# Causal masking of the attention scores moved from TensorE mask matmuls to VectorE adds in PSUM, with the mask constants and semaphore counts adjusted

A Trainium2 kernel in raw Bass, reviewed for correctness before it was run.

## The reference

~~~python
import math
import jax, jax.numpy as jnp
from jax import lax
import numpy as np
D_MODEL = 2048
BATCH = 1
SEQ = 256
DEPTH = 2
D_MIX = D_MODEL
ATTN_WIDTH = D_MIX // 2
ATTN_HEAD_DIM = 128
ATTN_HEADS = ATTN_WIDTH // ATTN_HEAD_DIM
ROPE_DIM = ATTN_HEAD_DIM // 4
ROPE_THETA = 500000.0
MOBA_BLOCK = 256
MOBA_TOPK = 3
Q_CHUNK = 16
SSD_WIDTH = D_MIX - ATTN_WIDTH
SSD_HEAD_DIM = 64
SSD_HEADS = SSD_WIDTH // SSD_HEAD_DIM
SSD_GROUPS = 2
SSD_STATE = 128
SSD_CONV = 4
SSD_CHUNK = 128
CONV_DIM = SSD_WIDTH + 2 * SSD_GROUPS * SSD_STATE
IN_DIM = 3 * ATTN_WIDTH + SSD_WIDTH + CONV_DIM + SSD_HEADS
D_FF = 4 * D_MODEL
NORM_EPS = 1e-6
kernel_name = "hymba_moba_ssd_sandwich_trunk"
def rms_norm(x, gain):
    xf = x.astype(jnp.float32)
    inv = lax.rsqrt(jnp.mean(xf * xf, axis=-1, keepdims=True) + NORM_EPS)
    return (xf * inv).astype(x.dtype) * gain
def partial_rope(t, positions):
    half = ROPE_DIM // 2
    inv_freq = ROPE_THETA ** (-jnp.arange(half, dtype=jnp.float32) / half)
    ang = positions.astype(jnp.float32)[:, None, :, None] * inv_freq
    cos, sin = jnp.cos(ang), jnp.sin(ang)
    x1 = t[..., :half]
    x2 = t[..., half:ROPE_DIM]
    rot = jnp.concatenate([x1 * cos - x2 * sin, x2 * cos + x1 * sin], axis=-1).astype(t.dtype)
    return jnp.concatenate([rot, t[..., ROPE_DIM:]], axis=-1)
def moba_attention(q, k, v, positions):
    B_, H, S, Dh = q.shape
    n_blocks = -(-S // MOBA_BLOCK)
    pad = n_blocks * MOBA_BLOCK - S
    q = partial_rope(q, positions) * (Dh ** -0.5)
    k = partial_rope(k, positions)
    kb = jnp.pad(k, ((0, 0), (0, 0), (0, pad), (0, 0))).reshape(B_, H, n_blocks, MOBA_BLOCK, Dh)
    vb = jnp.pad(v, ((0, 0), (0, 0), (0, pad), (0, 0))).reshape(B_, H, n_blocks, MOBA_BLOCK, Dh)
    k_mean = jnp.mean(kb.astype(jnp.float32), axis=3)
    gate = jnp.einsum('bhsd,bhnd->bhsn', q.astype(jnp.float32), k_mean)
    q_block = jnp.arange(S) // MOBA_BLOCK
    past = jnp.arange(n_blocks)[None, :] < q_block[:, None]
    gate = jnp.where(past, gate, -jnp.inf)
    k_sel = min(MOBA_TOPK, n_blocks)
    _, idx = lax.top_k(gate, k_sel)
    valid = idx < q_block[None, None, :, None]
    n_chunks = S // Q_CHUNK
    q_c = q.reshape(B_, H, n_chunks, Q_CHUNK, Dh).transpose(2, 0, 1, 3, 4)
    idx_c = idx.reshape(B_, H, n_chunks, Q_CHUNK, k_sel).transpose(2, 0, 1, 3, 4)
    val_c = valid.reshape(B_, H, n_chunks, Q_CHUNK, k_sel).transpose(2, 0, 1, 3, 4)
    starts = jnp.arange(n_chunks, dtype=jnp.int32) * Q_CHUNK
    b_ix = jnp.arange(B_)[:, None, None, None]
    h_ix = jnp.arange(H)[None, :, None, None]
    key_off = jnp.arange(MOBA_BLOCK)
    def attend_chunk(args):
        qc, ic, vc, start = args
        own = start // MOBA_BLOCK
        k_g = kb[b_ix, h_ix, ic]
        v_g = vb[b_ix, h_ix, ic]
        k_own = lax.dynamic_index_in_dim(kb, own, axis=2, keepdims=False)
        v_own = lax.dynamic_index_in_dim(vb, own, axis=2, keepdims=False)
        s_sel = jnp.einsum('bhqd,bhqjkd->bhqjk', qc, k_g).astype(jnp.float32)
        s_sel = jnp.where(vc[..., None], s_sel, -jnp.inf).reshape(B_, H, Q_CHUNK, k_sel * MOBA_BLOCK)
        s_own = jnp.einsum('bhqd,bhkd->bhqk', qc, k_own).astype(jnp.float32)
        q_pos = start + jnp.arange(Q_CHUNK)
        k_pos = own * MOBA_BLOCK + key_off
        s_own = jnp.where(k_pos[None, :] <= q_pos[:, None], s_own, -jnp.inf)
        p = jax.nn.softmax(jnp.concatenate([s_sel, s_own], axis=-1), axis=-1).astype(v.dtype)
        p_sel = p[..., :k_sel * MOBA_BLOCK].reshape(B_, H, Q_CHUNK, k_sel, MOBA_BLOCK)
        p_own = p[..., k_sel * MOBA_BLOCK:]
        return (jnp.einsum('bhqjk,bhqjkd->bhqd', p_sel, v_g)
                + jnp.einsum('bhqk,bhkd->bhqd', p_own, v_own))
    out = lax.map(attend_chunk, (q_c, idx_c, val_c, starts))
    return out.transpose(1, 2, 0, 3, 4).reshape(B_, H, S, Dh)
def causal_depthwise_conv(x, w, b):
    K, C = w.shape
    out = lax.conv_general_dilated(x, w[:, None, :], window_strides=(1,), padding=[(K - 1, 0)],
                                   dimension_numbers=('NWC', 'WIO', 'NWC'), feature_group_count=C)
    return out + b
def segsum(x):
    T = x.shape[-1]
    xr = jnp.broadcast_to(x[..., :, None], x.shape + (T,))
    xr = jnp.where(jnp.tril(jnp.ones((T, T), dtype=bool), -1), xr, 0.0)
    cs = jnp.cumsum(xr, axis=-2)
    return jnp.where(jnp.tril(jnp.ones((T, T), dtype=bool)), cs, -jnp.inf)
def ssd_scan(x, a_dt, Bm, Cm):
    B_, S, H, P = x.shape
    G, N = Bm.shape[2], Bm.shape[3]
    E = H // G
    L = SSD_CHUNK
    nc = S // L
    xc = x.reshape(B_, nc, L, G, E, P)
    Bc = Bm.reshape(B_, nc, L, G, N)
    Cc = Cm.reshape(B_, nc, L, G, N)
    a = a_dt.reshape(B_, nc, L, G, E).transpose(0, 3, 4, 1, 2)
    a_cs = jnp.cumsum(a, axis=-1)
    decay_in = jnp.exp(segsum(a)).astype(x.dtype)
    cb = jnp.einsum('bclgn,bcsgn->bcgls', Cc, Bc)
    y_diag = jnp.einsum('bcgls,bgecls,bcsgep->bclgep', cb, decay_in, xc)
    decay_to_end = jnp.exp(a_cs[..., -1:] - a_cs).astype(x.dtype)
    chunk_states = jnp.einsum('bclgn,bgecl,bclgep->bcgepn', Bc, decay_to_end, xc)
    chunk_decay = jnp.exp(a_cs[..., -1]).astype(x.dtype)
    def step(state, inp):
        dec, new = inp
        return state * dec[..., None, None] + new, state
    init = jnp.zeros((B_, G, E, P, N), x.dtype)
    _, prev = lax.scan(step, init, (chunk_decay.transpose(3, 0, 1, 2),
                                    chunk_states.transpose(1, 0, 2, 3, 4, 5)))
    prev = prev.transpose(1, 0, 2, 3, 4, 5)
    y_off = jnp.einsum('bclgn,bcgepn,bgecl->bclgep', Cc, prev, jnp.exp(a_cs).astype(x.dtype))
    return (y_diag + y_off).reshape(B_, S, H, P)
def hybrid_mixer(h, positions, w_in, conv_w, conv_b, dt_bias, a_log, d_skip,
                 attn_out_norm, ssd_out_norm, w_out):
    B_, S, _ = h.shape
    proj = h @ w_in
    o1 = ATTN_WIDTH
    o2 = 2 * ATTN_WIDTH
    o3 = 3 * ATTN_WIDTH
    o4 = o3 + SSD_WIDTH
    o5 = o4 + CONV_DIM
    q, k, v, z, xbc, dt = jnp.split(proj, [o1, o2, o3, o4, o5], axis=-1)
    def heads(t):
        return t.reshape(B_, S, ATTN_HEADS, ATTN_HEAD_DIM).transpose(0, 2, 1, 3)
    attn = moba_attention(heads(q), heads(k), heads(v), positions)
    attn = attn.transpose(0, 2, 1, 3).reshape(B_, S, ATTN_WIDTH)
    attn = rms_norm(attn, attn_out_norm)
    xbc = jax.nn.silu(causal_depthwise_conv(xbc, conv_w, conv_b))
    xs, Bm, Cm = jnp.split(xbc, [SSD_WIDTH, SSD_WIDTH + SSD_GROUPS * SSD_STATE], axis=-1)
    dt = jax.nn.softplus(dt.astype(jnp.float32) + dt_bias.astype(jnp.float32))
    a = -jnp.exp(a_log.astype(jnp.float32))
    xh = xs.reshape(B_, S, SSD_HEADS, SSD_HEAD_DIM)
    y = ssd_scan(xh * dt[..., None].astype(xh.dtype), dt * a,
                 Bm.reshape(B_, S, SSD_GROUPS, SSD_STATE), Cm.reshape(B_, S, SSD_GROUPS, SSD_STATE))
    y = y + d_skip[:, None] * xh
    y = y.reshape(B_, S, SSD_WIDTH) * jax.nn.silu(z)
    y = rms_norm(y.reshape(B_, S, SSD_GROUPS, SSD_WIDTH // SSD_GROUPS),
                 ssd_out_norm.reshape(SSD_GROUPS, SSD_WIDTH // SSD_GROUPS)).reshape(B_, S, SSD_WIDTH)
    mix = jnp.concatenate([attn, y], axis=-1)
    return mix @ w_out
def setup_inputs(seed: int = 0) -> dict:
    key = jax.random.key(seed)
    ks = jax.random.split(key, 18)
    f32 = jnp.float32
    def normal(k, shape, scale):
        return jax.random.normal(k, shape, f32) * scale
    def gain(k, shape):
        return 1.0 + 0.05 * jax.random.normal(k, shape, f32)
    x = jax.random.normal(ks[0], (BATCH, SEQ, D_MODEL), f32)
    offset = jax.random.randint(ks[1], (BATCH, 1), 0, 4096, dtype=jnp.int32)
    positions = offset + jnp.arange(SEQ, dtype=jnp.int32)[None, :]
    dt_init = jnp.exp(jax.random.uniform(ks[9], (DEPTH, SSD_HEADS), f32,
                                         math.log(1e-3), math.log(1e-1)))
    dt_bias = dt_init + jnp.log(-jnp.expm1(-dt_init))
    a_log = jnp.log(jax.random.uniform(ks[10], (DEPTH, SSD_HEADS), f32, 1.0, 16.0))
    return {
        "x": x,
        "positions": positions,
        "pre_mix_norm": gain(ks[2], (DEPTH, D_MODEL)),
        "post_mix_norm": gain(ks[3], (DEPTH, D_MODEL)),
        "pre_mlp_norm": gain(ks[4], (DEPTH, D_MODEL)),
        "post_mlp_norm": gain(ks[5], (DEPTH, D_MODEL)),
        "w_in": normal(ks[6], (DEPTH, D_MODEL, IN_DIM), D_MODEL ** -0.5),
        "conv_w": normal(ks[7], (DEPTH, SSD_CONV, CONV_DIM), SSD_CONV ** -0.5),
        "conv_b": normal(ks[8], (DEPTH, CONV_DIM), 0.01),
        "dt_bias": dt_bias,
        "a_log": a_log,
        "d_skip": gain(ks[11], (DEPTH, SSD_HEADS)),
        "attn_out_norm": gain(ks[12], (DEPTH, ATTN_WIDTH)),
        "ssd_out_norm": gain(ks[13], (DEPTH, SSD_WIDTH)),
        "w_out": normal(ks[14], (DEPTH, D_MIX, D_MODEL), D_MIX ** -0.5),
        "w_up": normal(ks[15], (DEPTH, D_MODEL, D_FF), D_MODEL ** -0.5),
        "w_down": normal(ks[16], (DEPTH, D_FF, D_MODEL), D_FF ** -0.5),
    }
def reference(x, positions, pre_mix_norm, post_mix_norm, pre_mlp_norm, post_mlp_norm,
              w_in, conv_w, conv_b, dt_bias, a_log, d_skip, attn_out_norm, ssd_out_norm,
              w_out, w_up, w_down):
    for l in range(DEPTH):
        h = rms_norm(x, pre_mix_norm[l])
        h = hybrid_mixer(h, positions, w_in[l], conv_w[l], conv_b[l], dt_bias[l], a_log[l],
                         d_skip[l], attn_out_norm[l], ssd_out_norm[l], w_out[l])
        x = x + rms_norm(h, post_mix_norm[l])
        h = rms_norm(x, pre_mlp_norm[l])
        h = jnp.square(jax.nn.relu(h @ w_up[l])) @ w_down[l]
        x = x + rms_norm(h, post_mlp_norm[l])
    return x
_drawn_inputs = setup_inputs
def setup_inputs(seed=0):
    import zlib
    import numpy as np
    out = dict(_drawn_inputs(seed))
    spreads = {}
    factors = {'conv_b': 6.096}
    for name, (base, spread) in spreads.items():
        noise = np.random.default_rng([zlib.crc32(name.encode()), seed]).standard_normal(out[name].shape)
        drawn = base * np.exp(spread * noise) if base else spread * noise
        out[name] = __import__('jax').numpy.asarray(drawn.astype(out[name].dtype))
    for name, factor in factors.items():
        out[name] = (out[name] * factor).astype(out[name].dtype)
    return out
~~~

## The kernel before

This version passed the check below.

Parts that the change does not touch are left out, as marked.

~~~python
from contextlib import ExitStack
import itertools
import numpy as np
import concourse.bass as bass
from concourse import mybir
ALU = mybir.AluOpType
ACT = mybir.ActivationFunctionType
AX = mybir.AxisListType
F32 = mybir.dt.float32
F32R = mybir.dt.float32r
I32 = mybir.dt.int32
BF16 = mybir.dt.bfloat16
P = 128
DEPTH, D, SEQ, DFF = 2, 2048, 256, 8192
TT = SEQ // P
KT = D // P
HEADS, DH, ROPE, THETA = 8, 128, 32, 500000.0
HALF = ROPE // 2
AW = HEADS * DH
SH, SP_, SG, SN, TAPS = 16, 64, 2, 128, 4
SW = SH * SP_
CONV = SW + 2 * SG * SN
EPS = 1e-6
NEG = -3e38
RING = 4
CK = 2
CB = 512
NC = KT // CK
W = CK * CB
WARM_UP, WARM_MIX = 5, 9
FIRST_WARM = (3, 2, 5)
AHEAD = 3
B_XBC, B_Q, B_K, B_V, B_Z, B_OUT, B_MLP = 0, 3, 5, 7, 9, 11, 15
QUARTERS = 4
QB = DFF // QUARTERS // CB
NB = B_MLP + QUARTERS * 2 * QB
MIX_SLOTS = B_MLP * NC
COL_Q, COL_K, COL_V, COL_Z, COL_XBC = 0, AW, 2 * AW, 3 * AW, 3 * AW + SW
COL_DT = COL_XBC + CONV
NCT = CONV // P
G_MIX, G_MLP, G_ATTN, G_SSD = 0, KT, 2 * KT, 2 * KT + AW // P
G_TAP = G_SSD + SW // P
G_BIAS = G_TAP + TAPS * NCT
NPRM = G_BIAS + NCT
PE_DT, PE_DT_TURN, PE_DECAY, PE_CB, PE_STATE = 7, 10, 17, 28, 31
PE_XTOK = [21, 21, 23, 23]
PE_SEG = [34 + 2 * i for i in range(8)]
PE_YD = [38 + 2 * i for i in range(8)]
PE_YOFF = [48, 52]
PE_SCORE = [59 + 5 * p for p in range(4)]
PE_PT = [s + 3 for s in PE_SCORE]
PE_PV = [s + 5 for s in PE_SCORE]
PE_ATTNT = [84, 85, 86, 87]
PE_SSDT = [83, 85, 90, 91]
PRM_SLOT = 2
AD_DIAG, AD_DTT, AD_DT, AD_DECAY, AD_XDT, AD_CB, AD_STATE = 8, 11, 14, 21, 30, 32, 35
AD_XTOK = [25, 25, 27, 27]
AD_SEG = [38 + 2 * i for i in range(8)]
AD_Y = [44 + 4 * j for j in range(4)]
AD_CONV = {11: (0, 0), 12: (0, 1), 17: (1, 0), 19: (1, 1), 23: (2, 0), 27: (2, 1)}
AD_SILU = [13, 21, 28]
AD_SKIP = [28, 29, 31, 32]
AD_ROPE = [37, 39, 45, 47, 53, 55, 60, 62]
AD_SOFT = [s + 4 for s in PE_SCORE]
AD_PT = [s + 7 for s in PE_SCORE]
AD_O = [s + 9 for s in PE_SCORE]
AD_ATTN_NORM = 85
AD_ATTNT = [88, 89, 90, 91]
AD_SSDT = [87, 89, 94, 95]
ATTNT_BANK, SSDT_BANK = [0, 1, 3, 0], [2, 2, 2, 3]
X_SUM, X_MS, X_INV, X_EPS, Y_SUM, Y_PRE, Y_MS, Y_INV, A_MS, A_INV, S0_MS, S0_INV, S1_MS, S1_INV = range(14)
NST = 14
DT_IN, DT_ABS, DT_EXP, DT_TMP, DT_S, DT_S2, DT, A_DT = range(8)
SQ_X0, SQ_S0, SQ_A, SQ_S1, SQ_Y0, SQ_X1 = 8, 10, 12, 14, 22, 30
SQ_Y1 = SQ_X1 + TT * QB
DVE_LINKS = 38
SHIFT, ROOM = 16, 128
NORM_PE = {0: (2, 3), 2: (4, 5), 3: (6, 7)}
NORM_BEFORE = {AHEAD: (0, 1), AHEAD + 1: (2, 3)}
NORM_BEHIND = {AHEAD + 2: (4,), AHEAD + 3: (5,), AHEAD + 4: (6,), AHEAD + 5: (7,)}
FIRST_BEHIND = {AHEAD + 1: (4,), AHEAD + 2: (5,), AHEAD + 3: (6,), AHEAD + 4: (7,)}
def is_first(q, i):
    return type(q) is int and type(i) is int and q == 0 and i == 0
def leaves(b):
    return NC * (b + 1) + AHEAD - 1
def trunk(nc, x, positions, pre_mix_norm, post_mix_norm, pre_mlp_norm, post_mlp_norm, w_in, conv_w,
          conv_b, dt_bias, a_log, d_skip, attn_out_norm, ssd_out_norm, w_out, w_up, w_down, out):
    ctx = ExitStack()
    with ctx:
        def sb(name, shape, dt=F32):
            return ctx.enter_context(nc.sbuf_tensor(name, shape, dt))
        raw = sb("raw", [P, RING, W])
        w_hi = sb("w_hi", [P, RING, W], F32R)
        w_lo_room = sb("w_lo", [P, RING * W + ROOM], F32R)
        x_sb = sb("x_sb", [P, TT, D])
        a_both = sb("a_both", [P, KT, 2, SEQ], F32R)
        u_hi = sb("u_hi", [P, KT, SEQ], F32R)
        u_lo = sb("u_lo", [P, KT, SEQ], F32R)
        ybuf = sb("ybuf", [P, TT * D])
        xbcT = sb("xbcT", [P, NCT, SEQ])
        x_tok = sb("x_tok", [P, TT, SW])
        v_tok = sb("v_tok", [P, TT, AW])
        zg = sb("zg", [P, D])
        b_tok = sb("b_tok", [P, SG, SN])
        convr = sb("convr", [P, 2, 2, TAPS - 1 + SEQ])
        wk = sb("wk", [P, 4, CB])
        cbm = sb("cbm", [P, TT * SG, P])
        wdt_both = sb("wdt_both", [P, 2 * KT * SH + P - 2 * SH], F32R)
        ident = sb("ident", [P, P])
        tri = sb("tri", [P, P])
        low = sb("low", [P, P], F32R)
        cmask = sb("cmask", [P, P], BF16)
        ident_b = sb("ident_b", [P, P], BF16)
        ones = sb("ones", [P, P])
        cosT = sb("cosT", [ROPE, SEQ])
        sinT = sb("sinT", [ROPE, SEQ])
        inv_row = sb("inv_row", [P, SEQ])
        prm = sb("prm", [P, NPRM])
        prm_next = sb("prm_next", [P, DEPTH, NPRM])
        row = sb("row", [P, 3, SH])
        row_all = sb("row_all", [P, DEPTH + 1, 3, SH])
        minus_half = sb("minus_half", [P, 2])
        freq = sb("freq", [ROPE, 2])
        sq = sb("sq", [P, TT, 4])
        ysq = sb("ysq", [P, TT, 4])
        st = sb("st", [P, NST, TT])
        dts = sb("dts", [P, 8, TT, SH])
        adt_hi = sb("adt_hi", [P, TT, SH], F32R)
        adt_lo = sb("adt_lo", [P, TT, SH], F32R)
        decay = sb("decay", [P, 2, SH])
        mx = sb("mx", [P, 4])
        rs = sb("rs", [P, 4])
        rinv = sb("rinv", [P, 4])
        ssq = sb("ssq", [P, 3, TT])
        wide = [ctx.enter_context(nc.psum_tensor(f"wide{i}", [P, 4, CB], F32)) for i in range(2)]
        acc = [[wide[0][:, 2 * i + j] for j in range(2)] for i in range(2)]
        M = [wide[1][:, i] for i in range(4)]
# ... lines 138 to 145 left out
        def displaced(block, c):
            return block == B_XBC + 1 and c >= RING or B_XBC + 1 < block < B_V
        qk = ybuf[:, :].rearrange("p (h s) -> p h s", s=SEQ)
        attn = ybuf[:, 0:TT * AW].rearrange("p (h t d) -> p h t d", t=TT, d=DH)
        y = ybuf[:, :].rearrange("p (t n) -> p t n", t=TT)
# ... lines 151 to 170 left out
        per = dict(
# ... lines 172 to 197 left out
            u_ready=up_banks,
            dve_chain=DVE_LINKS,
        )
        sem = {n: ctx.enter_context(nc.semaphore(n)) for n in per}
        raw_landed = [ctx.enter_context(nc.semaphore(f"raw_landed{s}")) for s in range(RING)]
        acc_free = [ctx.enter_context(nc.semaphore(f"acc_free{i}")) for i in range(2)]
# ... lines 204 to 206 left out
        x_landed = [ctx.enter_context(nc.semaphore(f"x_landed{c}")) for c in range(4)]
        once = {n: ctx.enter_context(nc.semaphore(n)) for n in names}
# ... lines 209 to 316 left out
        def _(pool):
            step, ready = once["const_step"], once["const_ready"]
            pool.memset(ident[:], 0.0).then_inc(step, 1)
            pool.memset(sq[:], 0.0).then_inc(sem["mm_done"], RING)
            pool.memset(ysq[:], 0.0).then_inc(acc_free[0], 2)
# ... lines 322 to 326 left out
            pool.wait_ge(step, 1)
            pool.affine_select(out=ident[:], in_=ident[:], compare_op=ALU.not_equal, fill=1.0, base=0,
                               pattern=[[-1, P]], channel_multiplier=1).then_inc(once["ident_ready"], 1)
            load_parameters(pool, G_ATTN, AW // P, attn_out_norm, "out_norms_landed")
            load_parameters(pool, G_SSD, SW // P, ssd_out_norm, "out_norms_landed")
            pool.memset(tri[:], 1.0).then_inc(step, 1)
            pool.memset(low_w, 1.0).then_inc(step, 1)
            pool.memset(cmask_w, 0.0).then_inc(step, 1)
            pool.memset(wdt_w, 0.0).then_inc(step, 1)
            pool.memset(ones[:], 1.0).then_inc(ready, 1)
            pool.memset(convr[:, :, :, 0:TAPS - 1], 0.0).then_inc(ready, 1)
            pool.wait_ge(step, 5)
            pool.affine_select(out=tri[:], in_=tri[:], compare_op=ALU.is_ge, fill=0.0, base=0,
                               pattern=[[1, P]], channel_multiplier=-1).then_inc(ready, 1)
            pool.affine_select(out=low_w, in_=low_w, compare_op=ALU.is_gt, fill=0.0, base=0,
                               pattern=[[-1, P]], channel_multiplier=1).then_inc(step, 1)
            pool.affine_select(out=cmask_w, in_=cmask_w, compare_op=ALU.is_ge, fill=NEG, base=0,
                               pattern=[[-1, P]], channel_multiplier=1).then_inc(step, 1)
            pool.wait_ge(x_landed[1], 16)
            for i, a in enumerate((dt_bias, a_log, d_skip)):
                pool.dma_start(row_all[:, 0:DEPTH, i], a.partition_broadcast(P)).then_inc(once["row_landed"], 16)
            pool.wait_ge(step, 7)
            pool.tensor_copy(ident_b[:], ident[:]).then_inc(ready, 1)
            pool.tensor_copy(low[:], low_w).then_inc(ready, 1)
            pool.tensor_copy(cmask[:], cmask_w).then_inc(ready, 1)
            pool.tensor_copy(wdt_both[:, 2 * KT * SH:], wdt_w).then_inc(ready, 1)
            pool.wait_ge(once["table_sin"], 2)
            pool.tensor_tensor(tab_turn, tab_sin, tab_sin, ALU.mult).then_inc(step, 1)
            pool.wait_ge(step, 8)
            pool.tensor_scalar(cosT[:], tab_turn, -2.0, 1.0, ALU.mult, ALU.add).then_inc(once["table_ready"], 1)
            pool.memset(row_all[:, DEPTH], 0.0).then_inc(once["row_ready"], 1)
            pool.wait_ge(once["row_landed"], 16 * 3)
            pool.tensor_copy(row[:], row_all[:, 0]).then_inc(once["row_ready"], 1)
            pool.wait_ge(once["row_ready"], 2)
            for l in range(DEPTH):
                def power(name, n, k_out, k_in, waited, w_n):
                    pool.wait_ge(*upto(waited, l, w_n))
                    return pool.tensor_tensor(st[:, k_out], st[:, k_in], minus_half[:], ALU.pow)
                def y_power(n, t):
                    pool.wait_ge(*upto("y_ms", l, TT * n + t + 1))
                    pool.tensor_tensor(st[:, Y_INV, t:t + 1], st[:, Y_MS, t:t + 1], minus_half[:, t:t + 1],
                                       ALU.pow).then_inc(sem["y_inv"], 1)
                pool.wait_ge(sem["mm_done"], RING + chunk(l * NB, 0))
                pool.dma_start(wdt, w_in[bass.ds(l, 1), :, COL_DT:COL_DT + SH]
                               .rearrange("a (k p) n -> p (a k) n", p=P)).then_inc(sem["wdt_landed"], 16)
                power("x_inv", 1, X_INV, X_MS, "x_ms", 1).then_inc(sem["x_inv"], 1)
                def seg_weights(i):
                    t, g, hh = i // 4, i // 2 % 2, i % 2
                    h0 = g * 8 + hh * 4
                    if i == 0:
                        pool.wait_ge(*upto("xdt_ready", l, 4))
# ... lines 378 to 380 left out
                    for dst, a, done in ((seg_hi, adt_hi, "sega_hi"), (seg_lo, adt_lo, "sega_ready")):
                        pool.tensor_tensor(four(dst[i % 2]), tri[:].unsqueeze(1).broadcast_to([P, 4, P]),
                                           a[:, t, h0:h0 + 4].bitcast(F32).unsqueeze(2)
                                           .broadcast_to([P, 4, P]), ALU.mult).then_inc(sem[done], 1)
                def rope_cos(r):
                    pool.wait_ge(*upto("rope_swapped", l, r + 1))
                    pool.wait_ge(once["table_ready"], 1)
                    pool.tensor_tensor(qk[0:ROPE, 2 * r:2 * r + 2], qk[0:ROPE, 2 * r:2 * r + 2],
                                       cosT[:].unsqueeze(1).broadcast_to([ROPE, 2, SEQ]),
                                       ALU.mult).then_inc(sem["rope_cos"], 1)
                for slot in range(PE_SEG[0] - 3, AD_ROPE[-1] + 1):
# ... lines 392 to 676 left out
        def _(pe):
# ... lines 678 to 682 left out
            pe.wait_ge(once["mix_landed"], 16)
            pe.transpose(M[2][:, 0:KT], probs[0:KT, 0:P], ident[0:KT, 0:KT]).then_inc(once["prm_first"], 1)
            warm(FIRST_WARM[1], M[0])
            def turn_parameters():
# ... lines 687 to 692 left out
            def take(b, c):
                pe.wait_ge(sem["split_done"], RING + 1 + chunk(b, c))
            def token_chunk(c, banks, s_hi, s_lo, tiles=range(TT), loaded=False):
                for kk, t in itertools.product(range(CK), tiles):
                    k = c * CK + kk
# ... lines 698 to 705 left out
                elif c == NC - 1:
                    ins.then_inc(sem["tile_done"], 1)
            def feature_chunk(c, par, first_ready=None, hi_ready=None, lo_ready=None, late=None):
                def o(m):
                    return acc[par][m // 2][:, m % 2 * SEQ:(m % 2 + 1) * SEQ]
# ... lines 711 to 750 left out
            def half_chunk(c, b):
# ... lines 752 to 755 left out
                def high_weights():
                    for kk in range(2 * CK):
                        kt = c4 * 2 * CK + kk
                        for m in range(2):
# ... lines 760 to 765 left out
                            ins = pe.matmul(banks[m], wh, a_both[:, kt].rearrange("p a s -> p (a s)"),
                                            start=(kt == 0), stop=(kt == KT - 1), skip_group_check=True)
                    return ins
                def low_weights():
                    for kk in range(2 * CK):
                        for m in range(2):
                            ins = pe.matmul(banks[m][:, 0:SEQ], w(w_lo_off, kk, m), a_hi[:, c4 * 2 * CK + kk],
                                            start=False, stop=False, skip_group_check=True)
                    return ins
                if c % 2 == 0:
# ... lines 776 to 784 left out
            def wide_chunk(c, j, b, first_ready=None, hi_ready=None, lo_ready=None):
                def w(a, kk, m):
                    return a[:, c % RING, kk * CB + m * P:kk * CB + (m + 1) * P]
                if lo_ready:
                    take(b, c)
                    for kk in range(CK):
                        k = c * CK + kk
                        pe.wait_ge(*(hi_ready if kk else first_ready))
                        for m in range(CB // P):
                            pe.matmul(wide[j][:, m, 0:SEQ], w(w_hi_off, kk, m), a_hi[:, k], start=(k == 0), stop=False,
                                      skip_group_check=True)
                            pe.matmul(wide[j][:, m, 0:SEQ], w(w_lo_off, kk, m), a_hi[:, k], start=False, stop=False,
                                      skip_group_check=True)
                    pe.wait_ge(*lo_ready)
                    for kk in range(CK):
                        for m in range(CB // P):
                            ins = pe.matmul(wide[j][:, m, SEQ:2 * SEQ], w(w_hi_off, kk, m), a_lo[:, c * CK + kk],
                                            start=False, stop=False, skip_group_check=True)
                    ins.then_inc(sem["mm_done"], 1)
                    return
                def high_weights():
                    for kk in range(CK):
                        k = c * CK + kk
                        for m in range(CB // P):
# ... lines 809 to 812 left out
                            ins = pe.matmul(wide[j][:, m], wh, a_both[:, k].rearrange("p a s -> p (a s)"),
                                            start=(k == 0), stop=(k == KT - 1), skip_group_check=True)
                    return ins
                def low_weights():
                    for kk in range(CK):
                        k = c * CK + kk
                        for m in range(CB // P):
                            ins = pe.matmul(wide[j][:, m, 0:SEQ], w(w_lo_off, kk, m), a_hi[:, k], start=False, stop=False,
                                            skip_group_check=True)
                    return ins
                if c % 2 == 0:
# ... lines 824 to 832 left out
            for l in range(DEPTH):
                def x_turn(n, j, tiles=range(TT)):
                    if j % 2 == 0 or tiles != range(TT) or (l, n, j) == (0, 0, 1):
                        for t in tiles:
                            pe.wait_ge(*x_there(l, n, j // 2, t, j if tiles == (1,) or (l, n) == (0, 0) else 1))
                    if j >= 4:
                        pe.wait_ge(*upto("xT_ready", l, 8 * n + j - 3))
                    if tiles == (1,):
                        pe.wait_ge(sem["tile_hi"], 2 * (2 * l + n - 1) + j + 1)
                    for kk in range(2):
                        for t in tiles:
                            k = 2 * j + kk
                            ins = pe.transpose(M[j % 4][:, kk * SEQ + t * P:kk * SEQ + (t + 1) * P],
                                               x_sb[:, t, k * P:(k + 1) * P], ident[:])
                    ins.then_inc(sem["xT_mm" if TT - 1 in tiles else "tile_turned"], 1)
                def first_turns(n, n_warm, bank):
                    for j in range(2):
                        x_turn(n, j, (0,))
                    warm(n_warm, bank)
                    for j in range(2):
                        x_turn(n, j, (1,))
                def first_waits(n):
                    return (upto("xT_first", l, n + 1), upto("xT_hi", l, 8 * n + 1), upto("xT_ready", l, 8 * n + 1))
                def inv_row_and_dt():
                    pe.wait_ge(once["const_ready"], 7)
                    pe.wait_ge(*upto("diag_ready", l, 1))
                    for t in range(TT):
                        ins = pe.matmul(M[0][:, t * P:(t + 1) * P], ones[:], diag[:, t], start=True, stop=True)
                    ins.then_inc(sem["diag_mm"], 1)
                    pe.wait_ge(*upto("wdt_ready", l, 1))
                    o = M[1][:, 0:SEQ]
                    for k in range(KT):
                        w = wdt_both[:, k * 2 * SH:k * 2 * SH + P]
                        pe.matmul(o, w, a_hi[:, k], start=(k == 0), stop=False)
                        ins = pe.matmul(o, w, a_lo[:, k], start=False, stop=(k == KT - 1))
                    ins.then_inc(sem["dt_mm"], 1)
                def dt_turn():
                    pe.wait_ge(*upto("dtT_ready", l, 1))
                    for t in range(TT):
                        ins = pe.transpose(M[1][:, t * P:(t + 1) * P], dtT[:, t * P:(t + 1) * P], ident[:])
                    ins.then_inc(sem["dt_turned"], 1)
                def decays():
                    pe.wait_ge(*upto("adt_ready", l, 1))
                    pe.wait_ge(*upto("inv_row_ready", l, 1))
                    pe.matmul(M[0][:, 0:SH], low[:].bitcast(F32), dts[:, A_DT, 0], start=True, stop=True)
                    pe.matmul(M[0][:, SH:2 * SH], tri[:], dts[:, A_DT, 1], start=True, stop=True)\
                        .then_inc(sem["decay_mm"], 1)
                def x_tokens(i):
# ... lines 881 to 883 left out
                    for k in range(4):
                        ins = pe.transpose(M[i][:, k * P:(k + 1) * P], xbcT[:, 4 * g + k, t * P:(t + 1) * P],
                                           ident[:])
                    ins.then_inc(sem["xtok_mm"], 1)
                def b_tokens_and_cb():
# ... lines 889 to 891 left out
                    for g in range(SG):
                        ins = pe.transpose(M[0][:, g * P:(g + 1) * P], xbcT[:, nx + g, 0:P], ident[:])
                    ins.then_inc(sem["btok_mm"], 1)
                    for t in range(TT):
# ... lines 896 to 906 left out
                def segment_sums(i):
# ... lines 908 to 910 left out
                    else:
                        pe.wait_ge(*upto("cbm_ready", l, 1))
                    pe.matmul(M[1][:], low[:], seg_hi[i % 2], start=True, stop=False)
                    pe.matmul(M[1][:], low[:], seg_lo[i % 2], start=False, stop=True).then_inc(sem["seg_mm"], 1)
                def y_diagonal(i):
                    t, g, hh = i // 4, i // 2 % 2, i % 2
                    pe.wait_ge(*upto("segm_ready", l, i + 1))
                    if i == 0:
                        pe.wait_ge(*upto("state_ready", l, 1))
                        pe.wait_ge(*upto("xdt_ready", l, 4))
                    if i in (4, 6):
                        pe.wait_ge(*upto("y_added", l, i // 2 - 1))
                    for h in range(4):
                        o = (hh * 4 + h) * SP_
                        ins = pe.matmul(M[3 * g][:, o:o + SP_], seg_e[i % 2][:, h * P:(h + 1) * P],
                                        x_tok[:, t, g * CB + o:g * CB + o + SP_], start=True, stop=True)
                    ins.then_inc(sem["yd_mm"], 1)
                def y_offset(g):
                    if g == 1:
                        pe.wait_ge(*upto("sege_ready", l, 8))
                    pe.matmul(M[2 - g][:], xbcT[:, SW // P + SG + g, P:2 * P], wk[:, 2 + g], start=True,
                              stop=True).then_inc(sem["yoff_mm"], 1)
                def scores(p):
                    pe.wait_ge(*upto("rope_ready", l, 4 + p + 1))
                    if p == 0:
                        pe.wait_ge(*upto("y_added", l, 4))
                    else:
                        pe.wait_ge(*upto("pt_v", l, p))
                    for hh in range(2):
                        h = 2 * p + hh
                        o = M[0][:, hh * SEQ:(hh + 1) * SEQ]
                        pe.matmul(o, qk[:, h, P:SEQ], qk[:, HEADS + h], start=(hh == 0), stop=False,
                                  skip_group_check=True)
                        pe.matmul(o[:, P:SEQ], ident_b[:], cmask[:], start=False, stop=True,
                                  skip_group_check=True)
                    for hh in range(2):
                        h = 2 * p + hh
                        o = M[3][:, hh * P:(hh + 1) * P]
                        pe.matmul(o, qk[:, h, 0:P], qk[:, HEADS + h, 0:P], start=(hh == 0), stop=False,
                                  skip_group_check=True)
                        ins = pe.matmul(o, ident_b[:], cmask[:], start=False, stop=True, skip_group_check=True)
                    ins.then_inc(sem["score_mm"], 1)
                def probs_turn(p):
                    pe.wait_ge(*upto("probs_ready", l, p + 1))
                    if p == 0:
                        pe.wait_ge(*upto("yoff_mul", l, 2))
                    else:
                        pe.wait_ge(*upto("attn_out", l, p))
                    for hh in range(2):
                        for i in range(3):
                            ins = pe.transpose(M[1 + 2 * hh][:, i * P:(i + 1) * P],
                                               probs[:, (3 * hh + i) * P:(3 * hh + i + 1) * P], ident[:])
                    ins.then_inc(sem["pt_mm"], 1)
                def values(p):
                    pe.wait_ge(*upto("pt_a", l, p + 1))
                    pe.wait_ge(*upto("pt_v", l, p + 1))
                    pe.wait_ge(*left(l, B_V + p // 2, 2))
                    for hh in range(2):
                        h = 2 * p + hh
                        v0, v1 = (v_tok[:, t, h * DH:(h + 1) * DH] for t in range(TT))
                        a10, a11, a00 = (probsT[:, (3 * hh + i) * P:(3 * hh + i + 1) * P] for i in range(3))
                        o = M[1][:, 2 * hh * P:(2 * hh + 1) * P]
                        pe.matmul(o, a00, v0, start=True, stop=True)
                        o = M[1][:, (2 * hh + 1) * P:(2 * hh + 2) * P]
                        pe.matmul(o, a10, v0, start=True, stop=False)
                        ins = pe.matmul(o, a11, v1, start=False, stop=True)
                    ins.then_inc(sem["pv_mm"], 1)
                def attn_turn(j):
# ... lines 979 to 982 left out
                    for kk in range(2):
                        for t in range(TT):
                            ins = pe.transpose(M[ATTNT_BANK[j]][:, kk * SEQ + t * P:kk * SEQ + (t + 1) * P],
                                               attn[:, 2 * j + kk, t, :], ident[:])
                    ins.then_inc(sem["attnT_mm"], 1)
                def ssd_turn(j):
# ... lines 989 to 993 left out
                    for kk in range(2):
                        for t in range(TT):
                            k = 2 * j + kk
                            ins = pe.transpose(M[SSDT_BANK[j]][:, kk * SEQ + t * P:kk * SEQ + (t + 1) * P],
                                               ys[:, t, k * P:(k + 1) * P], ident[:])
                    ins.then_inc(sem["ssdT_mm"], 1)
                if l:
# ... lines 1001 to 1004 left out
                for slot in range(MIX_SLOTS):
# ... lines 1006 to 1022 left out
                    if b == 0:
                        feature_chunk(c, 0, *(() if slot else first_waits(0)), late=(lambda: x_turn(0, 1)) if (l, slot) == (0, 0) else None)
                    elif b < B_V:
                        half_chunk(c, l * NB + b)
# ... lines 1027 to 1113 left out
        def _(dve):
# ... lines 1115 to 1150 left out
            for l in range(DEPTH):
                links = [0]
                def link(ins):
                    links[0] += 1
                    ins.then_inc(sem["dve_chain"], 1)
# ... lines 1156 to 1192 left out
                def update_x(lay, n, c, t):
# ... lines 1194 to 1199 left out
                    for i in range(pieces):
                        cols = slice(c * CB + i * n_cols, c * CB + (i + 1) * n_cols)
                        src = wk[:, 1 + t] if n and c == 3 else y[:, t, cols]
                        dve.scalar_tensor_tensor(x_sb[:, t, cols], src, st[:, Y_INV, t:t + 1], x_sb[:, t, cols],
                                                 ALU.mult, ALU.add).then_inc(sem[f"x_ready{t}"], 1)
                def norm_turn(n, slot, gain, split):
                    if (l, n) != (0, 0) and slot in (AHEAD, AHEAD + 1):
# ... lines 1207 to 1260 left out
                def conv(b, k):
                    n0 = 16 * b + 8 * k
                    dve.wait_ge(*(upto("half_scaled", l, half(b, k)) if b else left(l, 0, k + 1)))
                    for tap in range(TAPS - 1, -1, -1):
                        for m in range(2):
# ... lines 1266 to 1276 left out
                            ins.then_inc(sem["conv_step"], 1)
                def two(a):
                    return a.rearrange("p (m s) -> p m s", m=2)
                inv_two = inv_row[:].unsqueeze(1).broadcast_to([P, 2, SEQ])
# ... lines 1281 to 1289 left out
                for slot in range(AHEAD, MIX_SLOTS + AHEAD):
# ... lines 1291 to 1306 left out
                    if slot == AD_DIAG:
                        dve.wait_ge(*upto("x_inv", l, 1))
                        for t in range(TT):
                            ins = dve.tensor_scalar(diag[:, t], ident[:], st[:, X_INV, t:t + 1], None, ALU.mult)
                        ins.then_inc(sem["diag_ready"], 1)
                        dve.wait_ge(*upto("wdt_hi_ready", l, 1))
                        dve.tensor_tensor(wdt_lo, wdt, wdt_hi.bitcast(F32), ALU.subtract)\
                            .then_inc(sem["wdt_ready"], 1)
                    if slot == leaves(0):
                        dve.wait_ge(*through(l, 0))
                        dve.wait_ge(*upto("inv_row_ready", l, 1))
                        for k in range(2):
                            dve.tensor_tensor(convr[:, k, :, TAPS - 1:], two(acc[0][k][:]), inv_two, ALU.mult)\
                                .then_inc(acc_free[0], 1)
                    if slot in AD_CONV:
# ... lines 1322 to 1346 left out
                    if slot == AD_CB:
                        dve.wait_ge(*upto("cb_mm", l, 1))
                        dve.tensor_tensor(cbm[:], four(M[1][:]), tri[:].unsqueeze(1).broadcast_to([P, 4, P]),
                                          ALU.mult).then_inc(sem["cbm_ready"], 1)
                    for i in range(8):
                        if slot == AD_SEG[i]:
                            dve.wait_ge(*upto("sege_ready", l, i + 1))
                            dve.tensor_tensor(four(seg_e[i % 2]), four(seg_e[i % 2]),
                                              cbm[:, i // 2].unsqueeze(1).broadcast_to([P, 4, P]), ALU.mult)\
                                .then_inc(sem["segm_ready"], 1)
                    for j in range(4):
                        if slot == AD_Y[j]:
# ... lines 1359 to 1361 left out
                            ysg = ys[:, t, g * CB:(g + 1) * CB]
                            dve.tensor_tensor(ysg, ysg, M[3 * g][:], ALU.add).then_inc(sem["y_added"], 1)
                            if t:
                                dve.wait_ge(*upto("yoff_mm", l, g + 1))
# ... lines 1366 to 1368 left out
                                dve.wait_ge(*upto("yoff_mul", l, g + 1))
                                dve.wait_ge(*upto("y_added", l, j + 1))
                                dve.tensor_tensor(ysg, ysg, wk[:, 2 + g], ALU.add).then_inc(sem["yoff_added"], 1)
                    for r in range(8):
                        if slot == AD_ROPE[r]:
                            dve.stream_shuffle(rope_t, qk[0:ROPE, 2 * r:2 * r + 2],
                                               [(i + HALF) % ROPE for i in range(ROPE)])\
                                .then_inc(sem["rope_swapped"], 1)
                            dve.wait_ge(*upto("rope_swapped", l, r + 1))
                            dve.tensor_tensor(rope_t, rope_t,
                                              sinT[:].unsqueeze(1).broadcast_to([ROPE, 2, SEQ]), ALU.mult)\
                                .then_inc(sem["rope_mul"], 1)
                        if slot == AD_ROPE[r] + 1:
                            dve.wait_ge(*upto("rope_mul", l, r + 1))
                            dve.wait_ge(*upto("rope_cos", l, r + 1))
                            rot = qk[0:ROPE, 2 * r:2 * r + 2]
                            dve.tensor_tensor(rot, rot, rope_t, ALU.add).then_inc(sem["rope_ready"], 1)
                    for p in range(4):
                        if slot == AD_SOFT[p]:
                            dve.wait_ge(*upto("score_mm", l, p + 1))
                            mxv = mx[:].rearrange("p (h t) -> p h t", t=TT)
                            link(dve.tensor_reduce(mxv[:, :, 1], two(M[0][:]), AX.X, ALU.max))
                            link(dve.tensor_reduce(mxv[:, :, 0], two(M[3][:, 0:2 * P]), AX.X, ALU.max))
                            dve.tensor_scalar(mx[:], mx[:], -(DH ** -0.5), None, ALU.mult)\
                                .then_inc(sem["nmax_ready"], 1)
                        if slot == AD_PT[p]:
                            dve.wait_ge(*upto("pt_mm", l, p + 1))
                            dve.tensor_copy(probsT[:, 3 * P:6 * P], M[3][:, 0:3 * P]).then_inc(sem["pt_v"], 1)
                            link(dve.reciprocal(rinv[:], rs[:]))
                        if slot == AD_O[p]:
                            dve.wait_ge(*upto("pv_mm", l, p + 1))
                            dve.tensor_tensor(four(ybuf[:, p * CB:(p + 1) * CB]), four(M[1][:]),
                                              rinv[:].unsqueeze(2).broadcast_to([P, 4, P]), ALU.mult)\
                                .then_inc(sem["attn_out"], 1)
                    if slot == AD_ATTN_NORM:
                        dve.wait_ge(*upto("squared", l, SQ_A))
                        dve.tensor_scalar(st[:, A_MS], ssq[:, 0], 1.0 / AW, EPS, ALU.mult, ALU.add)\
                            .then_inc(sem["attn_ms"], 1)
                    if slot == AD_ATTN_NORM + 1:
                        dve.wait_ge(*upto("attn_inv", l, 1))
                        for t in range(TT):
                            ins = dve.tensor_scalar(attn[:, :, t], attn[:, :, t], st[:, A_INV, t:t + 1], None,
                                                    ALU.mult)
                        ins.then_inc(sem["attn_ready"], 1)
                    for g in range(SG):
# ... lines 1414 to 1421 left out
                        if slot == leaves(B_Z + g) + 1:
                            dve.wait_ge(*upto("squared", l, SQ_S1 if g else SQ_S0))
                            dve.tensor_scalar(st[:, ms], ssq[:, 1 + g], 1.0 / CB, EPS, ALU.mult, ALU.add)\
                                .then_inc(sem["ssd_ms"], 1)
                        if slot == leaves(B_Z + g) + 2:
# ... lines 1427 to 1462 left out
                    for i, k in itertools.product(range(1, B_V), range(2)):
                        if slot == half_slot(i, k):
                            dst = half_home(i, k)
                            dve.wait_ge(*upto("right_half", l, half(i, k)))
                            dve.tensor_tensor(dst, pair(1 - k)[:, :, 0:SEQ], dst, ALU.add).then_inc(acc_free[1 - k], 2)
                            dve.wait_ge(*half_left(l, i, k))
                            dve.tensor_tensor(dst, dst, inv_two, ALU.mult).then_inc(sem["half_scaled"], 1)
# ... lines 1470 to 1511 left out
                def down_pair(q, i):
                    for j in range(2):
# ... lines 1514 to 1518 left out
                        def down_add(t):
                            yp = y[:, t, n * CB:(n + 1) * CB]
                            dve.tensor_tensor(yp, yp, down_acc[j][t], ALU.add).then_inc(sem[f"down_left{j}"], 1)
                        def down_gain(t):
                            yp = y[:, t, n * CB:(n + 1) * CB]
# ... lines 1524 to 1577 left out
_INS = ["x", "positions", "pre_mix_norm", "post_mix_norm", "pre_mlp_norm", "post_mlp_norm", "w_in", "conv_w",
        "conv_b", "dt_bias", "a_log", "d_skip", "attn_out_norm", "ssd_out_norm", "w_out", "w_up", "w_down"]
def kernel(**inputs):
# ... lines 1581 to 1584 left out
    for name in _INS:
        a = np.ascontiguousarray(inputs[name])
        arrays[f"in_{name}"] = a
        args.append(nc.dram_tensor(f"in_{name}", a.shape, mybir.dt.from_np(a.dtype), kind="ExternalInput").ap())
    args.append(nc.dram_tensor("out_0", (1, SEQ, D), F32, kind="ExternalOutput").ap())
# ... lines 1590 to 1593 left out
~~~

## The change

The causal mask used to be added to each score tile by an extra matmul of a bf16 identity with a bf16 mask. The new version keeps only the query-key matmuls on TensorE. VectorE adds an fp32 mask in place to the diagonal score blocks in PSUM, just before the row maxima are taken. This removes four mask matmuls per head pair and the bf16 identity, and the semaphore totals follow.

~~~diff
--- before.py
+++ after.py
@@ -72,9 +72,9 @@
 NST = 14
 DT_IN, DT_ABS, DT_EXP, DT_TMP, DT_S, DT_S2, DT, A_DT = range(8)
 SQ_X0, SQ_S0, SQ_A, SQ_S1, SQ_Y0, SQ_X1 = 8, 10, 12, 14, 22, 30
 SQ_Y1 = SQ_X1 + TT * QB
-DVE_LINKS = 38
+DVE_LINKS = 46
 SHIFT, ROOM = 16, 128
 NORM_PE = {0: (2, 3), 2: (4, 5), 3: (6, 7)}
 NORM_BEFORE = {AHEAD: (0, 1), AHEAD + 1: (2, 3)}
 NORM_BEHIND = {AHEAD + 2: (4,), AHEAD + 3: (5,), AHEAD + 4: (6,), AHEAD + 5: (7,)}
@@ -108,10 +108,9 @@
         wdt_both = sb("wdt_both", [P, 2 * KT * SH + P - 2 * SH], F32R)
         ident = sb("ident", [P, P])
         tri = sb("tri", [P, P])
         low = sb("low", [P, P], F32R)
-        cmask = sb("cmask", [P, P], BF16)
-        ident_b = sb("ident_b", [P, P], BF16)
+        cmask = sb("cmask", [P, P])
         ones = sb("ones", [P, P])
         cosT = sb("cosT", [ROPE, SEQ])
         sinT = sb("sinT", [ROPE, SEQ])
         inv_row = sb("inv_row", [P, SEQ])
@@ -345,9 +344,8 @@
             pool.wait_ge(x_landed[1], 16)
             for i, a in enumerate((dt_bias, a_log, d_skip)):
                 pool.dma_start(row_all[:, 0:DEPTH, i], a.partition_broadcast(P)).then_inc(once["row_landed"], 16)
             pool.wait_ge(step, 7)
-            pool.tensor_copy(ident_b[:], ident[:]).then_inc(ready, 1)
             pool.tensor_copy(low[:], low_w).then_inc(ready, 1)
             pool.tensor_copy(cmask[:], cmask_w).then_inc(ready, 1)
             pool.tensor_copy(wdt_both[:, 2 * KT * SH:], wdt_w).then_inc(ready, 1)
             pool.wait_ge(once["table_sin"], 2)
@@ -853,9 +851,9 @@
                         x_turn(n, j, (1,))
                 def first_waits(n):
                     return (upto("xT_first", l, n + 1), upto("xT_hi", l, 8 * n + 1), upto("xT_ready", l, 8 * n + 1))
                 def inv_row_and_dt():
-                    pe.wait_ge(once["const_ready"], 7)
+                    pe.wait_ge(once["const_ready"], 6)
                     pe.wait_ge(*upto("diag_ready", l, 1))
                     for t in range(TT):
                         ins = pe.matmul(M[0][:, t * P:(t + 1) * P], ones[:], diag[:, t], start=True, stop=True)
                     ins.then_inc(sem["diag_mm"], 1)
@@ -938,18 +936,15 @@
                         pe.wait_ge(*upto("pt_v", l, p))
                     for hh in range(2):
                         h = 2 * p + hh
                         o = M[0][:, hh * SEQ:(hh + 1) * SEQ]
-                        pe.matmul(o, qk[:, h, P:SEQ], qk[:, HEADS + h], start=(hh == 0), stop=False,
-                                  skip_group_check=True)
-                        pe.matmul(o[:, P:SEQ], ident_b[:], cmask[:], start=False, stop=True,
+                        pe.matmul(o, qk[:, h, P:SEQ], qk[:, HEADS + h], start=(hh == 0), stop=True,
                                   skip_group_check=True)
                     for hh in range(2):
                         h = 2 * p + hh
                         o = M[3][:, hh * P:(hh + 1) * P]
-                        pe.matmul(o, qk[:, h, 0:P], qk[:, HEADS + h, 0:P], start=(hh == 0), stop=False,
-                                  skip_group_check=True)
-                        ins = pe.matmul(o, ident_b[:], cmask[:], start=False, stop=True, skip_group_check=True)
+                        ins = pe.matmul(o, qk[:, h, 0:P], qk[:, HEADS + h, 0:P], start=(hh == 0), stop=True,
+                                        skip_group_check=True)
                     ins.then_inc(sem["score_mm"], 1)
                 def probs_turn(p):
                     pe.wait_ge(*upto("probs_ready", l, p + 1))
                     if p == 0:
@@ -1386,8 +1381,13 @@
                     for p in range(4):
                         if slot == AD_SOFT[p]:
                             dve.wait_ge(*upto("score_mm", l, p + 1))
                             mxv = mx[:].rearrange("p (h t) -> p h t", t=TT)
+                            dve.wait_ge(once["const_ready"], 6)
+                            hidden = cmask[:].unsqueeze(1).broadcast_to([P, 2, P])
+                            late, early = two(M[0][:])[:, :, P:SEQ], two(M[3][:, 0:2 * P])
+                            link(dve.tensor_tensor(late, late, hidden, ALU.add))
+                            link(dve.tensor_tensor(early, early, hidden, ALU.add))
                             link(dve.tensor_reduce(mxv[:, :, 1], two(M[0][:]), AX.X, ALU.max))
                             link(dve.tensor_reduce(mxv[:, :, 0], two(M[3][:, 0:2 * P]), AX.X, ALU.max))
                             dve.tensor_scalar(mx[:], mx[:], -(DH ** -0.5), None, ALU.mult)\
                                 .then_inc(sem["nmax_ready"], 1)
~~~

## The check

The check is the build for the chip, then a run in the instruction-level simulator with its race detector on. The run must end, and the outputs must be finite and agree with the reference within bounds. The ways it can end:

A. it passes
B. a data race: two accesses to the same memory (SBUF, PSUM or DRAM) that nothing orders, a PSUM bank conflict among them
C. a semaphore race: a wait that different increments can meet, or an increment or clear that is not ordered with a wait and can change what the wait sees
D. deadlock or hang: instructions wait on each other for ever, whether the build finds the cycle, the simulator stops, or the run times out
E. NaN or inf turns up in an output or on the way
F. wrong values: finite, but they differ from the reference by more than the check allows
G. a read of memory that was never written or still holds another tile's data, or an access out of bounds
H. the build refuses the kernel: no space, an operand or instruction that the hardware rules do not allow, or a check of the builder such as low-precision accumulation
I. the chip stops the program with an error

## The review, before the run

**Mask geometry.** The old `matmul(o, ident_b, cmask)` added `ident.T @ cmask`, which is `cmask[q, k]`. The `affine_select` keeps 0 where `p - j >= 0` and fills `NEG` above the diagonal. The new adds use the same orientation. `late = two(M[0][:])[:, :, P:SEQ]` covers columns 128:256 and 384:512, which were `o[:, P:SEQ]` for hh = 0 and 1. `early = two(M[3][:, 0:2 * P])` covers both 128-column blocks. The broadcast mask is `[P, 2, P]`, matching both views.

**Accumulation flags.** In each bank hh = 0 uses `start=True`, and hh = 1 uses `start=False` on disjoint columns. The Trainium skill's PSUM page says the first clears written-bits over the whole bank, so the second overwrites instead of adding. This was already the scheme. With the mask matmuls gone, each region gets one matmul with `stop=True`. VectorE reads only columns that were just written.

**PSUM ordering, M[0] and M[3].**
- PE write to DVE read-modify-write: `dve.wait_ge(*upto("score_mm", l, p + 1))`, whose increment sits on the last score matmul.
- DVE add to DVE reduce: both adds go through `link`. Its wait is in omitted lines. The old code already relied on it, since `tensor_scalar(mx...)` follows two linked reduces with no other wait.
- DVE add to ScalarE exponential: `nmax_ready` is raised after adds and reduces. The ScalarE side is not shown, but it needs `mx` and so must wait there.
- Next PE write: `scores(p+1)` waits on `pt_v`, and `probs_turn(p)`, which reuses M[3], waits on `probs_ready`. Both come after the exponential.
- For p = 0, `y_added` 4 closes the earlier use of M[0] and M[3] by `y_diagonal`.
- `values` uses M[1], so it does not share a bank with the adds.

**Semaphore counts.** `const_ready` had seven increments: `ones`, `convr`, `tri`, `ident_b`, `low`, `cmask`, `wdt_both`. Without `ident_b` there are six. PE's wait falls from 7 to 6 and the new DVE wait is 6, so both wait for the full total. `dve_chain` gains two links for each of four pairs, and 38 + 8 = 46 matches `DVE_LINKS`. Layer 1 targets are therefore offset correctly. `step` is untouched: five, then seven, then eight.

**Cross-engine constant.** `cmask` is written by Pool and now read by DVE. The direct `const_ready` wait orders them. Pool raises it long before slot 63, and nothing in that chain depends on the softmax, so the wait adds no cycle.

**Operands and space.** Each add has one PSUM input and one SBUF input, all fp32, which satisfies the PSUM page's rule of at most one PSUM tensor input and 4-byte writes. The SBUF budget is unchanged: 512 bytes per partition for the fp32 mask replaces two bf16 tensors of 256 bytes.

**Numerics.** `-3e38` plus a score of ordinary size stays finite in fp32. After scaling by 128^-0.5 it is about -2.65e37, and its exponential is zero. Every row keeps its diagonal key, so the maximum is a real score and the row sum is positive. The bf16 mask gave the same effect.

**Least trusted place.** The omitted lines deserve the least trust. A surviving use of `ident_b`, for example in `warm`, would stop the build. A surviving wait for `const_ready` 7 would hang. An early warm-up could not have used `ident_b`, because the visible `warm(FIRST_WARM[1], M[0])` runs after only parameter and identity waits, before that copy is ordered. A wait on a lower `const_ready` count becomes no weaker, since each remaining constant arrives at the same or an earlier count.

Chances: A 90, B 3, C 1, D 2, E 1, F 1, G 0.5, H 1, I 0.5.

Forecast: A

## The result

The version passed the check. It also gave the right result on a Trainium2 chip.

## Which parts matter

Each of these was run through the same check:

- the change without its part at lines 857 to 857 (from `pe.wait_ge(once["const_ready"], 7)`) of the kernel before: deadlocked ("DeadlockException: Deadlock detected! / simulate(): machine quiescent with 18 timeline(s) still parked — deadlock: /   core 0 I-1201: parked on SemWait { wait: SyncWait { sync_type: semaphore, id: 137, ant_name: Some("xdt_ready"), wait_mode: sem_ge_imm, wait_value: Some(4), wait_reg: None }, receive_overhead_ns: 8 }")

## Why

**Constant count.** The visible code raises `const_ready` seven times before the change: after `ones`, `convr`, `tri`, `ident_b`, `low`, `cmask` and the tail of `wdt_both`. Removing the `ident_b` copy leaves six. PE's wait in `inv_row_and_dt` became `pe.wait_ge(once["const_ready"], 6)`, which is again the full total.

The run with the old line kept decides this: it deadlocked. In code order, Pool raises its constants before its layer loop, and inside the loop waits for `xdt_ready` in `seg_weights(0)`. PE waits on `const_ready` in `inv_row_and_dt` (`PE_DT` is 7) before it issues the matmuls that raise `dt_mm`, long before `y_diagonal(0)` (`PE_YD[0]` is 38). With a wait for 7, PE is held by an increment that no longer exists, so `dt_mm` never comes.

The printed message shows one parked wait, `xdt_ready` at 4, without naming its engine. Of the visible waiters, PE cannot have reached its own, so Pool's is the likely one. That is downstream of the cause: the lines that raise `xdt_ready` are left out, and its dependence on `dt_mm` is inferred from the dt names.

**Mask against its reader.** VectorE reads `cmask`, which Pool writes. `dve.wait_ge(once["const_ready"], 6)` orders the two directly. They are also ordered through PE, which passes its own wait for 6 before it reaches the score matmul that raises `score_mm`. The change without the VectorE wait was not run.

**Score banks.** `dve.wait_ge(*upto("score_mm", l, p + 1))` puts the adds after both banks' matmuls, because the increment sits on the last one. The adds come before the reduces, and `nmax_ready` comes after both. From one pair to the next, PE returns to the banks behind `probs_ready` (M[3]) and `pt_v` (`scores(p + 1)`); the waits of `attn_turn` and `ssd_turn`, which use them after the last pair, are left out. Adding the mask after the reduces would let a hidden key set the maximum; not run.

Each head pair starts with `start=(hh == 0)`, so masked values from the last pair are overwritten. A start flag of False on both heads would, in M[0], add a later pair's scores onto the old ones; not run.

**Chain count.** Two more `link` calls for each of four pairs make 38 + 8 = 46 per layer. If `DVE_LINKS` had stayed 38, `link` waits through `upto` and no line left out checks the count, layer 1's targets would start at 38 with the semaphore already at 46, and every link wait of that layer would be met eight increments early. This was not run, and the rest of `link` is left out.

**Geometry and numbers.** M[0] holds the late queries against 256 keys per head; only keys 128 to 255 need the triangle, and `[:, :, P:SEQ]` selects them. M[3] holds 128 by 128 per head. Both views are `[P, 2, P]`, as `hidden` is. `-3e38` plus a score stays finite, and the diagonal key keeps each row's maximum real. A slice of `0:P` in M[0] would hide the wrong keys; not run.

**Not settled.** The pass shows that the whole holds together. Of the single parts, only PE's count was tested by leaving it out. ScalarE's exponential is not shown, so its wait on `nmax_ready` is inferred.

## On a chip

The version also gave the right result on a Trainium2 chip, so nothing is left open for that run. In general, the Trainium skill's VectorE page reports stale reads on the chip when one VectorE instruction reads what the one before wrote with no semaphore between, and the `tensor_scalar` on `mx` directly follows the second reduce, so it depends on the wait that `link` is taken to make, whose lines are left out. Between each add and its own reduce stands one other VectorE instruction, which in that page's measurements also removed the stale read; the order that the code asks for there is still `link`'s.

## The review in hindsight

The forecast was right. The step that decided it was the listing of all seven `const_ready` increments by name, then the check that both waits equal the new total of six. The review also said that "A surviving wait for `const_ready` 7 would hang", and the run with that line kept did deadlock.

Its other counts hold too: two links for each of four pairs gives 46, and the slices match the columns that the mask matmuls used.

One point was incomplete. The review wrote "The direct `const_ready` wait orders them" about `cmask`. The same order already follows from PE's wait for 6 and from `score_mm`, so the new VectorE wait looks like a second guard and not the only one. That changes nothing in the forecast.

The doubts that it kept, a surviving `ident_b` or a surviving wait for 7, concerned lines left out, and the pass closes them.

## What to carry to other kernels

When a change removes an instruction that raises a counted semaphore, list every remaining increment by name and compare the total with every wait on it. Here one wait left a single count too high deadlocked the kernel. The wait that the tool prints may be far downstream of that one, so follow it back through the engines in code order to the first wait that can no longer be met.
